# A change to a kernel

A Trainium2 kernel in raw Bass. Each change is traced through the code before it is run; then its result is given, and at the end why.

## The inputs

From the reference program:

~~~python
D_MODEL = 1024
BATCH = 1
SEQ = 128
DEPTH = 2
DEC_BATCH = 1
DEC_SEQ = 512
PAST_LEN = 128
GRID_W = 64
N_ATT_LAYERS = (DEPTH + 1) // 2
N_SSD_LAYERS = DEPTH // 2
EPS = 1e-6
MIX_W = D_MODEL
DA_HEADS = 4
DA_HD = 64
DA_QK_W = DA_HEADS * 2 * DA_HD
DA_V_W = DA_HEADS * 2 * DA_HD
POOL_W = MIX_W - DA_V_W
POOL_WINDOWS = (2, 4, 8, 16)
POOL_GROUPS = 4
POOL_GC = POOL_W // POOL_GROUPS
ATT_IN_W = 2 * DA_QK_W + DA_V_W + POOL_W
Q_BLOCK = 128
ROPE_THETA = 10000.0
ROPE_NF = DA_HD // 4
SSD_DI = 2 * D_MODEL
SSD_HEADDIM = 64
SSD_HEADS = SSD_DI // SSD_HEADDIM
SSD_GROUPS = 4
SSD_STATE = 128
SSD_CONV = 3
SSD_CHUNK = 128
SSD_XBC_W = SSD_DI + 2 * SSD_GROUPS * SSD_STATE
SSD_IN_W = SSD_DI + SSD_XBC_W + 2 * SSD_HEADS
D_FF = 2816
FFN_CONV = 3
kernel_name = "hybrid_diffusion_diffattn_pool_ssd_step"
~~~

The reference program's inputs, by name, type and shape:

~~~text
x_prompt: float32 [1, 128, 1024]
x_sample: float32 [1, 512, 1024]
cache_k: float32 [1, 1, 128, 4, 2, 64]
cache_v: float32 [1, 1, 128, 4, 128]
state_ssm_fwd: float32 [1, 1, 32, 64, 128]
state_ssm_bwd: float32 [1, 1, 32, 64, 128]
c: float32 [1, 1024]
c_ctx: float32 [1024]
ada_w: float32 [2, 1024, 6144]
ada_b: float32 [2, 6144]
norm_mix_g: float32 [2, 1024]
norm_ffn_g: float32 [2, 1024]
att_w_in: float32 [1, 1024, 2048]
att_lambda: float32 [1, 4, 64]
att_subln_g: float32 [1, 128]
pool_w: float32 [1, 4, 128, 128]
pool_scale: float32 [1, 512]
att_w_out: float32 [1, 1024, 1024]
ssd_w_in: float32 [1, 1024, 5184]
ssd_conv_w: float32 [1, 3, 3072]
ssd_conv_b: float32 [1, 3072]
ssd_dt_bias: float32 [1, 2, 32]
ssd_a_log: float32 [1, 2, 32]
ssd_d: float32 [1, 32]
ssd_norm_g: float32 [1, 2048]
ssd_w_out: float32 [1, 2048, 1024]
ffn_w_up: float32 [2, 1024, 5632]
ffn_conv_w: float32 [2, 3, 5632]
ffn_conv_b: float32 [2, 5632]
ffn_w_down: float32 [2, 2816, 1024]
final_norm_g: float32 [1024]
~~~

## The kernel

This version passes the check below. Parts that the changes do not touch are left out, as marked.

~~~python
import math
from contextlib import ExitStack
import numpy as np
import concourse.bass as bass
from concourse import mybir
F32 = mybir.dt.float32
F32R = mybir.dt.float32r
ALU = mybir.AluOpType
ACT = mybir.ActivationFunctionType
AXX = mybir.AxisListType.X
P = 128
D = 1024
KD = D // P
# ... lines 14 to 17 left out
HALVES = (slice(0, HALF), slice(HALF, W))
S0 = NP_ + 2
PADS = slice(NP_, S0)
# ... lines 21 to 34 left out
FFN_TILES = 2 * FT + 3 * KD
T_E = T_F0 + FFN_TILES
T_O = T_E + 40
T_F1 = T_O + 16
T_END = T_F1 + FFN_TILES
A_B, A_E, A_O = T_B, T_E, T_O
# ... lines 41 to 58 left out
N_PAR_DMA = sum((PARAM_AT[n_] + r_ - 1) // P - PARAM_AT[n_] // P + 1 for n_, r_ in PARAM_ROWS)
N_PAR_DMA_0 = sum(PARAM_AT[n_] < P for n_, r_ in PARAM_ROWS)
def att_schedule():
    after = {}
    def put(t, q, *ev):
        after.setdefault((t, q), []).append(ev)
# ... lines 65 to 91 left out
    after[(15, 3)] = after.get((15, 3), []) + [("pwin", 3, 0), ("pout", 3), ("out", 0), ("out", 1)] + \
        after.pop((16, 0)) + [("o_high", 3), ("o_low", 3), ("out", 2), ("pool", 3), ("p_low", 3)]
    out = []
    for t in range(16):
        for q in range(4):
            out.append(("mm", t, q))
            out += after.get((t, q), [])
# ... lines 99 to 128 left out
def ssd_schedule():
    after = {}
    def put(e, q, *ev):
        after.setdefault((e, q), []).append(ev)
# ... lines 133 to 135 left out
    for g in range(GROUPS):
# ... lines 137 to 155 left out
        if g == GROUPS - 1:
            for i, ks in ((6, (0, 1, 2, 3)), (10, (4, 5, 6)), (13, (7, 8, 9)), (16, (10, 11))):
                for k in ks:
# ... lines 159 to 164 left out
    for e in range(40):
        for q in range(2):
            out.append(("mm", e, q))
            out += sorted(after.pop((e, q), []), key=lambda ev: ev[1])
    for k in sorted(after):
        out += after[k]
# ... lines 171 to 182 left out
CS_LIST = [ev for ev in SSD if ev[0] in ("csb", "csf")]
# ... lines 184 to 186 left out
        self.eng, self.sem, self.n, self.off = eng, sem, 0, 0
# ... lines 188 to 200 left out
def build(nc, A, O):
    with ExitStack() as ctx:
# ... lines 203 to 248 left out
        raw = [fixed(f"raw{i}", [P, KD, P]) for i in range(4)]
        w_hi = [fixed(f"w_hi{i}", [P, KD, P], F32R) for i in range(2)]
# ... lines 251 to 325 left out
        w_hi.append(at("w_hi_x", [P, KD, P], F32R, x_tok_at)[0])
        w_lo.append(at("w_lo_x", [P, KD, P], F32R, x_tok_at + w_size)[0])
        assert 2 * w_size <= CHUNKS * 512 * 4
        T_X = T_O + 2
# ... lines 330 to 355 left out
        N_MID, N_ALL = CHUNKS * (GROUPS - 1), CHUNKS * GROUPS
# ... lines 357 to 373 left out
        h2_d, _end = h2("h2_d", 2, early_at)
        assert _end <= early_end
        H2_HI = ((h2_a, 0, 3), (h2_b, 3, 7))
        H2_LO = ((h2_c, 0, 5), (h2_d, 5, 7))
        H2_PADS = ((h2_a, 0, h2_c, 0, 0, 3), (h2_b, 0, h2_c, 3, 3, 5), (h2_b, 2, h2_d, 0, 5, 7))
        def h_at_k(n, k):
            if n == 3 and k < 7:
                hi, lo = (next(t[:, k - a_, 0:W] for t, a_, b_ in of if a_ <= k < b_) for of in (H2_HI, H2_LO))
                return hi, lo
            return h_hi[:, k, :], h_lo[:, k, :]
        scr_x = nc.dram_tensor("scr_x", (P, KD, W), F32, kind="Internal").ap()
        scr_acs = nc.dram_tensor("scr_acs", (CHUNKS, 64, P), F32, kind="Internal").ap()
        ps = ctx.enter_context(nc.psum_tensor("ps", [P, 8 * 512], F32))
        def acc(slot):
            at0 = 1024 * slot + 512 - HALF
            return ps[:, at0:at0 + W]
        def so_slot(m):
            return m % 4
        def so_done(m):
            return T_O + (4 * (m // 2) + 2 * (m % 2) + 2 if m >= 2 else 3 + m)
        def acc_wide(slot):
            at0 = 1024 * slot + 512 - HALF - 1
            return ps[:, at0:at0 + W + 2]
        def att_acc(t, half):
            at0 = 512 * ((2 * t + half + 1) % 3)
            return ps[:, at0:at0 + HALVES[half].stop - HALVES[half].start]
        def x_bank(c):
            return 4 if c % 2 == 0 else 2
        def prob_sum(h, j, c):
            return 29 + 2 * (j % 2) if c else 5 * (h % 2) + j
        def fin_bank(c):
            return (4, 6, 0, 2, 4)[c]
        def bank(b, n=512, o=0):
            return ps[:, 512 * b + o:512 * b + o + n]
        def sem(name):
            return ctx.enter_context(nc.semaphore(name))
        raw_in = [sem(f"raw_in{i}") for i in range(4)]
        ada0_in = [sem(f"ada0_in{i}") for i in range(5)]
        x_back_hi = sem("x_back_hi")
        ada_att_in = [sem(f"ada_att_in{i}") for i in range(2)]
        ada1_in = [sem(f"ada1_in{i}") for i in range(4)]
        consts_in, par_dma, x_dma, bcast_in, wdt_in, ones_done = (sem(n) for n in
                                                       ("consts_in", "par_dma", "x_dma", "bcast_in", "wdt_in", "ones_done"))
        x_chunk = [sem(f"x_chunk{c}") for c in range(CHUNKS)]
        par_dma2, hs_hi_done, hs_ready = sem("par_dma2"), sem("hs_hi_done"), sem("hs_ready")
        x_spilled, x_back, rope_in, ck_dma, cv_dma0, cv_dma1 = (sem(n) for n in (
            "x_spilled", "x_back", "rope_in", "ck_dma", "cv_dma0", "cv_dma1"))
        inv_in = sem("inv_in")
        k_stored, v_stored, acs_stored, st_in_dma, st_stored, fg_in = (sem(n) for n in (
            "k_stored", "v_stored", "acs_stored", "st_in_dma", "st_stored", "fg_in"))
        R_in, R_used = [sem("R_in0"), sem("R_in1")], sem("R_used")
        RM_in = [sem("RM_in0"), sem("RM_in1")]
        RL_in = [sem("RL_in0"), sem("RL_in1")]
        w_hi_done, w_split, mm_done = sem("w_hi_done"), sem("w_split"), sem("mm_done")
        acc_free_dve, acc_free_act = sem("acc_free_dve"), sem("acc_free_act")
        dve_step = sem("dve_step")
        act_step = sem("act_step")
        par_ps = sem("par_ps")
        par_done = sem("par_done")
        svec_done = sem("svec_done")
        memset_done = sem("memset_done")
        xt_ps = sem("xt_ps")
        xt_done = sem("xt_done")
        wdt_hi_done = sem("wdt_hi_done")
        lam_e = sem("lam_e")
        lam_dma = sem("lam_dma")
        abc_done = sem("abc_done")
        lam_s = sem("lam_s")
        sv_moved = sem("sv_moved")
        ada_mm = sem("ada_mm")
        ada_rows = sem("ada_rows")
        ada_cols = sem("ada_cols")
        mod_done = sem("mod_done")
        sq_added = sem("sq_added")
        y_added = sem("y_added")
        sq_ready = sem("sq_ready")
        ss_done = sem("ss_done")
        ms_done = sem("ms_done")
        root_done = sem("root_done")
        diag_done = sem("diag_done")
        rb_done = sem("rb_done")
        t_done = sem("t_done")
        gain_done = sem("gain_done")
        shift_hi = sem("shift_hi")
        shift_lo = sem("shift_lo")
        raw_ready = sem("raw_ready")
        ffn_v = sem("ffn_v")
        h_hi_done = sem("h_hi_done")
        h_ready = sem("h_ready")
        att_mm = sem("att_mm")
        half_done = sem("half_done")
        half_free = sem("half_free")
        att_free_act = sem("att_free_act")
        att_free_dve = sem("att_free_dve")
        q_roped = sem("q_roped")
        k_roped = sem("k_roped")
        smax = sem("smax")
        att_a = sem("att_a")
        o_sqd = sem("o_sqd")
        o_root = sem("o_root")
        o_dg = sem("o_dg")
        o_hi = sem("o_hi")
        pool_y = sem("pool_y")
        pool_hi = sem("pool_hi")
        g_ready = sem("mix_ready")
        ffn_id = sem("ffn_id")
        ffn_silu = sem("ffn_silu")
        hm_done = sem("hm_done")
        ffn_hi = sem("ffn_hi")
        f_ready = sem("ffn_ready")
        dtT_mm = sem("dtT_mm")
        dtT_copied = sem("dtT_copied")
        dt_xb = sem("dt_xb")
        dt_exp = sem("dt_exp")
        da_done = sem("da_done")
        acs_done = sem("acs_done")
        tot_w = sem("tot_w")
        acs_exp = sem("acs_exp")
        ssd_mm = sem("ssd_mm")
        ssd_free_act = sem("ssd_free_act")
        ssd_free_dve = sem("ssd_free_dve")
        conv_id = sem("conv_id")
        conv_silu = sem("conv_silu")
        xw_done = sem("xw_done")
        st_done = sem("st_done")
        seg_exp = sem("seg_exp")
        W_done = sem("W_done")
        y_done = sem("y_done")
        yn_hi = sem("yn_hi")
        y_ready = sem("y_ready")
        y_sqd = sem("y_sqd")
        y_ss = sem("y_ss")
        yr_ms = sem("yr_ms")
        yr_root = sem("yr_root")
        yr_dg = sem("yr_dg")
        yr_rb = sem("yr_rb")
        rbs_done = sem("rbs_done")
        fin_ps = sem("fin_ps")
        fin_y = sem("fin_y")
        so_x = sem("so_x")
        da_read = sem("da_read")
        pmat_in = sem("pmat_in")
        y_stored = [sem("y_stored0"), sem("y_stored1"), sem("y_stored2")]
        fin_root = sem("fin_root")
        block = ctx.enter_context(nc.Block())
        def pcol(name, i=0):
            return par[:, PARAM_AT[name] + i:PARAM_AT[name] + i + 1]
        def modc(layer, j, k, s):
            i = layer * 48 + j * 8 + k
            return mod[:, i, s:s + 1]
        def h_done(n, k):
            return h_ready, 8 * n + k + 1
        def rrow(n):
            return rbs if n else rrow_att
        def sums(n):
            return sums0[:, :] if n == 0 else sums_[:, :]
        def acc_free(a_):
            ends = acc_ends[a_]
            return (acc_free_act if ends[0] == "act" else acc_free_dve), ends[1]
        acc_ends, count = [], {"act": 0, "dve": 0}
        for a_ in range(A_F1 + FFN_TILES):
            who = "dve"
            if A_E <= a_ < A_O and (a_ - A_E) % 10 >= 6:
                who = "act"
            count[who] += 1
            acc_ends.append((who, count[who]))
        def dve_accs(a_):
            assert acc_ends[a_][0] == "dve"
            return acc_ends[a_][1]
# ... lines 543 to 579 left out
        def _(sp):
# ... lines 581 to 625 left out
            def load(slot, t, src, k=KD):
                if not (isinstance(t, int) and t < 4):
                    sp.wait_ge(w_split, t - 3)
                sp.dma_start(raw[slot][:, 0:k, :], src).then_inc(raw_in[slot], 16)
# ... lines 630 to 701 left out
            def ffn(l, t0):
                for p, (m0, n) in enumerate(PARTS):
                    first = 2 * m0 + 8 * p + t0
# ... lines 705 to 731 left out
            ffn(0, T_F0)
            def row_loads(n, d_):
                g, c = divmod(n, CHUNKS)
                if n == N_MID + 1:
                    sp.wait_ge(mm_done, T_E + 40)
                elif n >= 2:
                    sp.wait_ge(R_used, 2 * row_before(n) + 1 + d_)
                src = scr_acs[c, 32 * d_ + g * GH:32 * d_ + (g + 1) * GH, :]
                sp.dma_start(row_home(n)[:, d_, :, :], src.partition_broadcast(P)).then_inc(rows_in(n, d_)[0], 16)
            def state_loads(g):
                if g:
                    sp.wait_ge(ssd_mm, SSD_USE[("init", g - 1, 1)] + 1)
                for d_, name in enumerate(("state_ssm_fwd", "state_ssm_bwd")):
                    src = A[name][0, 0, g * GH:(g + 1) * GH].rearrange("(q r) p n -> (r p) q n", r=2)
                    sp.dma_start(st_in[:, d_, :, :], src).then_inc(st_in_dma, 16)
            def state_stores(g):
                for d_, name in enumerate(("new_state_fwd", "new_state_bwd")):
                    dst = O[name][0, 0, g * GH:(g + 1) * GH].rearrange("(q r) p n -> (r p) q n", r=2)
                    sp.wait_ge(*ssd_end(("stT", g, d_)))
                    sp.dma_start(dst, st_out[:, :, :]).then_inc(st_stored, 16)
            def beside(tile):
                for ev in SSD:
                    if SSD_TILE[ev] != tile:
                        continue
                    if ev[0] == "init" and ev[2] == 1 and ev[1] + 1 < GROUPS:
                        state_loads(ev[1] + 1)
                    if ev[0] == "yd":
                        n = CHUNKS * ev[1] + ev[2]
                        after = () if n == N_MID - 2 else (n + 1, n + 2) if n in (N_MID - 1, N_MID) else (n + 2,)
                        for i in after if n != N_MID - 1 else (n + 1,):
                            for d_ in range(2):
                                if i < N_ALL:
                                    row_loads(i, d_)
                    if ev[0] == "stT":
                        state_stores(ev[1])
            LEAD = 5
            for e in range(40):
                load(e % 4, T_E + e, w_ssd[:, :, ssd_col(e):ssd_col(e) + P])
                if e == 3:
                    sp.wait_ge(acc_free_dve, dve_accs(A_E - 1))
                    sp.dma_start(scr_x, xT[:, :, :]).then_inc(x_spilled, 16)
                if e == 4 + LEAD:
                    sp.wait_ge(*ssd_end(("acsT", 0, 1)))
                    sp.dma_start(scr_acs.rearrange("c h i -> h c i"),
                                 acsT.rearrange("p (c i) -> p c i", c=CHUNKS)).then_inc(acs_stored, 16)
                    sp.wait_ge(acs_stored, 16)
                    state_loads(0)
                    sp.wait_ge(da_read, 1)
                    for n in range(2):
                        for d_ in range(2):
                            row_loads(n, d_)
                beside(e - LEAD)
            for t in range(4):
                load(t, T_O + t, w_so[:, (t // 2) * 8:(t // 2) * 8 + 8, (t % 2) * P:(t % 2 + 1) * P])
                beside(40 + t - LEAD)
            for tile in range(40 + 4 - LEAD, max(SSD_TILE.values()) + 1):
                beside(tile)
            for j in range(4):
                if j == 2:
                    sp.wait_ge(*ssd_end(("yd", 3, 4)))
                    sp.wait_ge(st_stored, 128)
                    sp.wait_ge(mm_done, T_X + 1)
                    sp.dma_start(xT[:, :, :], scr_x).then_inc(x_back, 16)
                load(j, T_O + 4 + j, w_so[:, (j % 2) * 8:(j % 2) * 8 + 8, (2 + j // 2) * P:(3 + j // 2) * P])
            with sp.Fori(2, 4) as i:
                for j in range(4):
                    load(j, T_O + 4 * i + j, w_so[:, (j % 2) * 8:(j % 2) * 8 + 8, bass.ds((2 * i + j // 2) * P, P)])
            ffn(1, T_F1)
            sp.wait_ge(f_ready, 2 * FT)
            sp.dma_start(fg_bc[:, :], A["final_norm_g"].partition_broadcast(P)).then_inc(fg_in, 16)
            for c in range(CHUNKS):
                dst = O["y_prompt"][0] if c == 0 else O["y_sample"][0, (c - 1) * P:c * P, :]
                sp.wait_ge(fin_y, c + 1)
                sp.dma_start(dst, y_out[c % 3][:, :]).then_inc(y_stored[c % 3], 16)
            sp.wait_ge(y_stored[0], 32)
            sp.wait_ge(y_stored[1], 32)
            sp.wait_ge(y_stored[2], 16)
            sp.wait_ge(k_stored, 64)
            sp.wait_ge(v_stored, 64)
            sp.wait_ge(st_stored, 128)
# ... lines 812 to 818 stand in the diff
                    loads, before = (nc.snap(v, bass.OrderedEngineSet([pool.engine])) for v in (loads, before))
                pool.wait_ge(ones_done, 1)
                pool.wait_ge(raw_in[j], loads)
# ... lines 822 to 828 stand in the diff
                    pool.wait_ge(w_hi_done, 2 * t + (1 + n_))
# ... lines 830 to 845 stand in the diff
                    pool.wait_ge(st_done, CS_AT[("csf", GROUPS - 2, 3)] + 1)
                    split(t % 4, t, t // 4, KD, slot=2, after=T_O)
                else:
                    split(t % 4, t, t // 4, KD, after=T_O + 1 if t == T_O + 4 else None)
            splits(T_O + 8, T_END - 8)
            splits(T_END - 8, T_END, last)
        @block.tensor
        def _(pe):
            mm, tr = nc.tensor.matmul, nc.tensor.transpose
            def steps(slot, aslot, x_of, ks, first=True, last=True, n=KD, ready=None, after=None, halves=HALVES):
                out = acc(aslot)
                for k in ks:
                    if ready is not None:
                        ready(k)
                    x_hi, x_lo = x_of(k)
                    for i, (w, x) in enumerate(((w_hi, x_hi), (w_hi, x_lo), (w_lo, x_hi))):
                        for cols in halves:
                            ins = mm(out[:, cols], w[slot][:, k, :], x[:, cols],
                                     start=first and k == 0 and i == 0, stop=last and k == n - 1 and i == 2)
                    if after is not None:
                        after(k)
                return ins
            def h_of(n):
                return lambda k: h_at_k(n, k)
            def g_of(k):
                return g_hi[:, k, :], g_lo[:, k, :]
            def y_of(part):
                return lambda k: (y_hi[:, 8 * part + k, :], y_lo[:, 8 * part + k, :])
            def begin(t, a_):
                pe.wait_ge(w_split, t + 1)
                if isinstance(a_, int):
                    if a_ >= 2:
                        pe.wait_ge(*acc_free(a_ - 2))
            def h_wait(n):
                def ready(k):
                    if k == 0 and n in (1, 3):
                        pe.wait_ge(shift_lo, min(n + 1, 3))
                    if (n, k) == (3, 7):
                        pe.wait_ge(shift_lo, 4)
                    pe.wait_ge(*h_done(n, k))
                return ready
            def ada_steps(steps, b=None):
                for s in steps:
                    raw_, sv = ada_bufs(s)
                    pe.wait_ge(*ada_landed(s))
                    if s == 0:
                        pe.wait_ge(svec_done, 2)
                    elif s % 4 == 0 and b is None:
                        pe.wait_ge(mod_done, s // 4)
                    if s == 16:
                        pe.wait_ge(sv_moved, 1)
                    for k in range(2):
                        for q in range(4):
                            ins = mm(bank(6 if b is None else b, 2 * P)[32 * q:32 * q + 32, :], sv[:, 2 * (s % 4) + k, :],
                                     raw_[:, k, 2 * P * q:2 * P * (q + 1)],
                                     start=k == 0 and (s % 4 == 0 if b is None else s % 2 == 0),
                                     stop=k == 1 and (s % 4 == 3 if b is None else s % 2 == 1))
                    if b is None:
                        ins.then_inc(ada_mm, 1)
                return ins
            def ada_turn(m, b=6):
                pe.wait_ge(ada_rows, m + 1)
                for j in range(2):
                    ins = tr(bank(b, P, j * P), ada_row_of(m)[:, j * P:(j + 1) * P], ident)
                return ins
            def burst(m):
                ada_steps(range(4 * m, 4 * m + 4))
            def ss(n):
                pe.wait_ge(sq_added, 7 * n)
                for c in range(CHUNKS):
                    ins = mm(bank(7, 1, c), sums(n)[:, chunk_col(c):chunk_col(c) + P], ones[:, 0:1], start=True,
                             stop=True)
                ins.then_inc(ss_done, 1)
            def rb(src, pair=4):
                mm(bank(pair, P), ones[:, :], src[:, 0, :], start=True, stop=True)
                return mm(bank(pair + 1), ones[:, :], src[:, 1:CHUNKS, :], start=True, stop=True)
            def norm_rb(n):
                pe.wait_ge(diag_done, n + 1)
                rb(diag).then_inc(rb_done, 1)
            pe.wait_ge(consts_in, 16)
# ... lines 926 to 955 left out
            def out_first(ks):
                for k in ks:
# ... lines 958 to 960 left out
                    for half, cols in enumerate(HALVES):
                        if (k, half) == (OUT_FIRST[0], 1):
                            pe.wait_ge(half_free, 16)
                        for i, (w, x) in enumerate(((w_hi, g_hi), (w_hi, g_lo), (w_lo, g_hi))):
# ... lines 965 to 967 left out
            for ev in ATT:
                kind = ev[0]
                if kind == "mm":
# ... lines 971 to 983 left out
                    for k in range(4 * (q % 2), 4 * (q % 2) + 4):
# ... lines 985 to 990 left out
                        for i, (w, x) in enumerate(((w_hi, x_hi), (w_hi, x_lo), (w_lo, x_hi))):
# ... lines 992 to 1002 left out
                if kind == "S":
# ... lines 1004 to 1009 left out
                    for half in range(2 if j else 1):
                        k0, n = (P + half * (KEYS // 2), KEYS // 2) if j else (0, P)
                        for c in range(2):
                            rows = slice(HD * c, HD * c + HD)
# ... lines 1014 to 1092 left out
            def ffn(l, t0, a0):
                n_ = 2 * l + 1
                for p, (m0, n) in enumerate(PARTS):
                    tp, ap = t0 + 2 * m0 + 8 * p, a0 + 2 * m0 + 8 * p
# ... lines 1097 to 1101 left out
                    def pair(i, peeled):
                        for half in range(2):
# ... lines 1104 to 1107 left out
                            def row(k, half=half):
                                if half == 0 and k == 5:
                                    ss(n_)
                                if half == 1 and k == l:
                                    norm_rb(n_)
                            steps(half, half, h_of(n_), range(KD), ready=h_wait(n_) if begins and half == 0 else None,
                                  after=row if begins else None).then_inc(mm_done, 1)
# ... lines 1115 to 1153 left out
            def y_part(k, tiles=(0, 1)):
                pe.wait_ge(y_ready, k + 1)
                part = k // KD
                for m in tiles:
                    t = T_O + 2 * part + m
# ... lines 1159 to 1171 left out
            for ev in SSD:
                kind = ev[0]
                if kind == "mm":
                    _, e, q = ev
                    t = T_E + e
# ... lines 1177 to 1254 left out
                elif kind == "cb":
                    pe.wait_ge(conv_silu, 6 * g + 2)
                    b = ssd_begin(ev)
                    cols = slice(chunk_col(ev[2]), chunk_col(ev[2]) + P)
# ... lines 1259 to 1281 left out
                elif kind == "yo":
# ... lines 1283 to 1285 left out
                    cols = slice(chunk_col(c), chunk_col(c) + P)
# ... lines 1287 to 1307 left out
            def so_tile(m):
                for part in range(2):
# ... lines 1310 to 1318 left out
                    steps(part, so_slot(m), y_of(part), range(KD), first=part == 0, last=part == 1,
                          after=y_sums_row if (m, part) == (2, 0) else None).then_inc(mm_done, 1)
# ... lines 1321 to 1337 left out
        def _(act):
# ... lines 1339 to 1356 left out
            A_(sv_in[:, :, 0:2], svec[:, :, :], ACT.Copy).then_inc(svec_done, 1)
# ... lines 1358 to 1362 left out
            SEGS = ((0, slice(0, NP_)), (1, slice(S0, S0 + NS)))
# ... lines 1364 to 1366 left out
            def high(n, k):
                act.wait_ge(gain_done, n + 1)
                hi, _ = h_at_k(n, k)
                for s_, cols in SEGS:
                    ins = A_(hi[:, cols], xT[:, k, cols], ACT.Copy, scale=gain1[:, n, k, s_:s_ + 1])
                ins.then_inc(h_hi_done, 1)
            def shift_high(n, after):
                act.wait_ge(mod_done, after)
                i = (n // 2) * 48 + 24 * (n % 2)
                A_(h_hi[:, :, PADS], mod[:, i:i + 8, :], ACT.Copy).then_inc(shift_hi, 1)
# ... lines 1377 to 1379 left out
            for (s_, cols), done in zip(SEGS[::-1], (hs_hi_done, h_hi_done)):
                for k in range(KD):
                    A_(h_hi[:, k, cols], xT[:, k, cols], ACT.Copy, scale=gain1[:, 0, k, s_:s_ + 1]).then_inc(done, 1)
            shift_high(0, 2)
            def late_constants():
                act.wait_ge(wdt_in, 16)
                A_(wdt_hi[:, :, :], wdt[:, :, :], ACT.Copy).then_inc(wdt_hi_done, 1)
# ... lines 1387 to 1394 left out
            for ev in ATT:
# ... lines 1396 to 1410 left out
                if kind == "trk":
# ... lines 1412 to 1415 left out
                    A_(kT[h % 2][:, NP_ + NS:], bank(b, P, P), ACT.Copy)
                    A_(k_out[:, :], bank(b, P), ACT.Copy).then_inc(att_free_act, 1)
                elif kind == "trv":
# ... lines 1419 to 1422 left out
                    A_(v_tok[h % 2][:, 0:CHUNKS, :], bank(b, CHUNKS * P, 3 * P), ACT.Copy).then_inc(att_free_act, 1)
# ... lines 1424 to 1436 left out
                elif kind == "T":
# ... lines 1438 to 1440 left out
                    A_(attT[j % 2][:, 0:n, :], bank(b, n * P, 3 * P), ACT.Copy).then_inc(att_free_act, 1)
                elif kind == "PV":
# ... lines 1443 to 1447 left out
                    A_(o_sb[:, col:col + P], bank(b, P), ACT.Copy).then_inc(att_free_act, 1)
# ... lines 1449 to 1457 left out
                elif kind == "o_high":
                    h = ev[1]
                    act.wait_ge(*att_end(("rbO", h)))
                    A_(g_hi[:, h, :], o_nrm[:, :], ACT.Copy).then_inc(o_hi, 1)
                elif kind == "pool":
# ... lines 1463 to 1465 left out
                    A_(g_hi[:, 4 + pool_group(g), :], bank(b, W, 512 - HALF), ACT.Copy,
                       scale=pcol("pool_scale", pool_group(g))).then_inc(pool_hi, 1)
            def square(n, m, free, buf, before=False):
# ... lines 1469 to 1471 left out
                if isinstance(m, int) and m == 0:
                    act.wait_ge(ss_done, n)
                    buf = sums(n)
                else:
                    act.wait_ge(sq_added, 7 * (n - 1) if isinstance(m, int) and m < 2 else m + (7 * n - 9))
                A_(buf, xT_at(m), ACT.Square).then_inc(sq_ready, 1)
                if isinstance(m, int) and m == 7 and n in (1, 3):
                    high(n, 7)
            def xT_at(m):
                return xT[:, m, :] if isinstance(m, int) else xT[:, bass.ds(m, 1), :]
            act.wait_ge(g_ready, 8)
            act.wait_ge(att_mm, ATT_USE[("ada", 3)] + 1)
            A_(sv_ffn[:, :, :], sv_in[:, :, :], ACT.Copy).then_inc(sv_moved, 1)
            for m in range(8):
                if m % 4 == 0:
                    act.wait_ge((x_back, x_back_hi)[m // 4], 16)
                if m:
                    high(1, m - 1)
                if m == 7:
                    shift_high(1, 5)
                square(1, m, (acc_free_dve, dve_accs(A_B + m)), sq[m % 2][:, :])
            root(1)
            def param_at(row):
                return par[:, bass.ds(row, 1)] if not isinstance(row, int) else par[:, row:row + 1]
            def ffn(l, t0, a0):
                wc = PARAM_AT["ffn_conv_w"] + l * 132
                n_ = 2 * l + 1
                for p, (m0, n) in enumerate(PARTS):
                    tp, ap = t0 + 2 * m0 + 8 * p, a0 + 2 * m0 + 8 * p
                    f0 = FT * l + m0
                    def pair(i):
                        for half, buf in enumerate((cg, cv)):
                            act.wait_ge(ffn_v, 2 * i + (2 * f0 + half + 1))
                            m = i + (m0 + FT * half)
                            if half == 0:
                                if isinstance(i, int) and f0 == 0:
                                    pass
                                else:
                                    act.wait_ge(ffn_silu, i + f0)
                            elif not (isinstance(i, int) and f0 == 0):
                                act.wait_ge(hm_done, i + f0)
                            for s_, cols in ((0, slice(0, S0)), (1, slice(S0, W))):
                                b_ = 24 + 2 * half + s_
                                ins = A_(buf[:, cols], acc(half)[:, cols], ACT.Identity, bias=small[:, b_:b_ + 1],
                                         scale=param_at(m + (wc + 44)))
                            ins.then_inc(ffn_id, 1)
                        act.wait_ge(acc_free_dve, 2 * i + dve_accs(ap))
                        A_(sg[:, :], cg[:, :], ACT.Silu).then_inc(ffn_silu, 1)
                        act.wait_ge(hm_done, i + (f0 + 1))
                        dst = g_hi[:, i, :] if isinstance(i, int) else g_hi[:, bass.ds(i, 1), :]
                        A_(dst, hm[:, :], ACT.Copy).then_inc(ffn_hi, 1)
                    pair(0)
                    with act.Fori(1, n) as i:
                        pair(i)
                    if p == 2 and l == 0:
                        ad = ap + 2 * n
                        def down(i):
                            for half in range(2):
                                square(n_ + 1, 2 * i + half, (acc_free_dve, 2 * i + (dve_accs(ad) + half)), sq[half][:, :])
                        down(0)
                        with act.Fori(1, 4) as i:
                            down(i)
            ffn(0, T_F0, T_F0)
            root(2)
            for k in range(KD):
                act.wait_ge(t_done, k + 1)
                for s_, cols in SEGS:
                    ins = A_(h_hi[:, k, cols], tn[k % 2][:, cols], ACT.Identity, bias=modc(1, 0, k, s_))
                ins.then_inc(h_hi_done, 1)
            act.wait_ge(dtT_mm, 1)
            A_(dt_T[:, :], bank(6, W, 512 - HALF)[0:64, :], ACT.Copy).then_inc(dtT_copied, 1)
            act.wait_ge(x_spilled, 32)
            def ssd_wait(key):
                act.wait_ge(ssd_mm, SSD_USE[key] + 1)
                return 4 + SSD_USE[key] % 4
            def conv_row(name, i):
                return par[:, PARAM_AT[name] + i:PARAM_AT[name] + i + 1]
            def y_high(k):
                if k == 0:
                    act.wait_ge(mm_done, T_E + 40)
                act.wait_ge(*ssd_end(("yd", k // 4, 4)))
                A_(y_hi[:, k, :], yg[:, k, :], ACT.Copy, scale=pcol("ssd_norm_g", k)).then_inc(yn_hi, 1)
# ... lines 1554 to 1559 stand in the diff
            for ev in SSD:
                kind = ev[0]
                if kind == "mm":
                    _, e, q = ev
                    if q == 0:
                        continue
                    what, m = ssd_tile(e)
                    g, i = divmod(e, 10)
                    act.wait_ge(mm_done, T_E + e + 1)
                    if what == "z":
# ... lines 1570 to 1575 stand in the diff
                    if i == 2 and g:
                        act.wait_ge(*ssd_end(("trx", g - 1, 3, 1)))
                    if i > 2:
                        act.wait_ge(*ssd_end(("trx", g, i - 3, 1)))
# ... lines 1580 to 1585 stand in the diff
                g = ev[1]
                if kind == "ynorm":
                    y_high(ev[2])
                elif kind == "dtT":
                    act.wait_ge(dt_xb, 1)
                    step(A_(dt_e, dt_x, ACT.Abs))
                    step.wait()
                    A_(dt_e, dt_e, ACT.Exp, scale=-1.0).then_inc(dt_exp, 1)
                elif kind == "acsT":
                    act.wait_ge(tot_w, 1)
                    A_(eacs[:, :, :], acs[:, :, :], ACT.Exp)
                    A_(dec[:, :, :], dec[:, :, :], ACT.Exp)
                    A_(wst[:, :, :], wst[:, :, :], ACT.Exp).then_inc(acs_exp, 1)
                    for i in range(2):
                        b = ssd_wait(ev + (i,))
                        A_(acsT[:, 512 * i:512 + 128 * i], bank(b, 512 - 384 * i)[0:64, :], ACT.Copy
                           ).then_inc(ssd_free_act, 1)
                elif kind in ("trB", "trx"):
                    for i in range(2):
                        b = ssd_wait(ev + (i,))
                        cs = slice(1, CHUNKS) if i == 0 else slice(0, 1)
                        dst = b_tok[g % 2][:, cs, :] if kind == "trB" else \
                            x_tok[g % 2][:, cs, ev[2] * P:(ev[2] + 1) * P]
                        if g >= 2 and i == 0 and (kind == "trB" or ev[2] == 0):
                            act.wait_ge(*ssd_end(("yd", g - 2, 4)))
                            act.wait_ge(st_done, CS_AT[("csf", g - 2, 3)] + 1)
                        A_(dst, bank(b, P * (4 if i == 0 else 1)).rearrange("p (c n) -> p c n", n=P), ACT.Copy
                           ).then_inc(ssd_free_act, 1)
                elif kind == "init":
                    d_ = ev[2]
                    b = ssd_wait(ev)
                    if g:
                        act.wait_ge(ssd_mm, SSD_USE[("yo", g - 1, 4, 1)] + 1)
                    A_(st_f[1][:, :] if d_ == 0 else st_b[:, 3, :], bank(b), ACT.Copy).then_inc(ssd_free_act, 1)
                elif kind == "seg":
                    n = 5 * g + ev[2]
                    c = ev[2]
                    for d_ in range(2):
                        act.wait_ge(*rows_in(n, d_))
                        R_ = row_home(n)
                        for r in range(GH):
                            i = 32 * d_ + GH * g + r
                            ins = A_(R_[:, d_, r, :], R_[:, d_, r, :], ACT.Relu, bias=acs[:, c, i:i + 1], scale=-1.0)
                        step(ins)
                        step.wait()
                        A_(R_[:, d_, :, :], R_[:, d_, :, :], ACT.Exp, scale=-1.0).then_inc(seg_exp, 1)
                elif kind == "stT":
                    for d_ in range(2):
                        b = ssd_wait(ev + (d_,))
                        if g or d_:
                            act.wait_ge(st_stored, 16 * (2 * g + d_))
                        A_(st_out[:, :, :], bank(b).rearrange("p (q n) -> p q n", q=4), ACT.Copy
                           ).then_inc(ssd_free_act, 1)
            for k in range(12, 16):
                y_high(k)
            act.wait_ge(yr_ms, 1)
            A_(small[:, 8:13], small[:, 0:5], ACT.Sqrt).then_inc(yr_root, 1)
            act.wait_ge(x_back, 32)
            act.wait_ge(mod_done, ADA_LAST + 1)
            for hi, i, _, _, k0, k1 in H2_PADS:
                ins = A_(hi[:, i:i + k1 - k0, PADS], mod[:, 72 + k0:72 + k1, :], ACT.Copy)
            ins.then_inc(shift_hi, 1)
            for m in range(KD):
                square(3, m, (so_x, m + 1), sq[m % 2][:, :], before=m < 7)
                if m == 7:
                    A_(h_hi[:, 7, PADS], mod[:, 79, :], ACT.Copy).then_inc(shift_hi, 1)
            root(3)
            ffn(1, T_F1, A_F1)
            for c in range(CHUNKS):
                act.wait_ge(fin_ps, c + 1)
                step(A_(x_sq[:, :], bank(fin_bank(c), D), ACT.Square, accum_out=small[:, 16 + c:17 + c]))
                step.wait()
                A_(small[:, 8 + c:9 + c], small[:, 16 + c:17 + c], ACT.Sqrt, bias=small[:, 63:64], scale=1.0 / D
                   ).then_inc(fin_root, 1)
        @block.vector
        def _(dve):
            tt, ts, stt, cp = nc.vector.tensor_tensor, nc.vector.tensor_scalar, nc.vector.scalar_tensor_tensor, \
                nc.vector.tensor_copy
            step = Steps(dve, dve_step)
            RANGES = ((0, slice(0, NP_)), (1, slice(S0, S0 + NS)))
# ... lines 1666 to 1688 left out
            def gain(n, after):
                ks = slice(0, KD)
                dve.wait_ge(mod_done, after)
# ... lines 1692 to 1694 left out
                stt(gain1[:, n, ks, :], mod[:, c0 + ks.start:c0 + ks.stop, :], 1.0,
                    bc(par[:, g0 + ks.start:g0 + ks.stop], 2, 2), ALU.add, ALU.mult).then_inc(gain_done, 1)
# ... lines 1697 to 1702 left out
            def add_square(n, m, buf):
                dve.wait_ge(sq_ready, m + (8 * n - 7))
                if not (isinstance(m, int) and m == 1):
# ... lines 1706 to 1730 left out
            def scale(slot, n):
                step(tt(acc(slot), acc(slot), rrow(n)[:, :], ALU.mult))
                step.wait()
            def side_pads(slot):
                step(cp(acc_wide(slot)[:, 0:W + 2:W + 1], acc(slot)[:, PADS]))
# ... lines 1736 to 1784 left out
            def pool_in(p_, half):
                t, buf = 12 + p_, pb_in[p_ % 3]
                src = att_acc(t, half)
                if half == 0:
                    if p_ == 1:
                        dve.wait_ge(*att_end(("trk", 3)))
                        dve.wait_ge(*att_end(("trv", 3)))
                        for buf_ in pb_in[1:]:
                            for a_, b_ in ((0, 8), (8 + NP_, 152), (152 + NS, 672)):
                                step(nc.vector.memset(buf_[:, a_:b_], 0.0))
# ... lines 1795 to 1967 left out
            def col(t_, m):
                return t_[:, m, :] if isinstance(m, int) else t_[:, bass.ds(m, 1), :]
            def residual(l, j, m, slot):
                for s_, cols in RANGES:
                    if isinstance(m, int):
# ... lines 1973 to 1976 left out
                    ins = stt(x_, acc(slot)[:, cols], gate, x_, ALU.mult, ALU.add)
# ... lines 1978 to 1996 left out
            def ffn(l, t0, a0):
                wc, bc_ = PARAM_AT["ffn_conv_w"] + l * 132, PARAM_AT["ffn_conv_b"] + l * 44
                n_ = 2 * l + 1
# ... lines 2000 to 2004 left out
                root_row(n_)
                for p, (m0, n) in enumerate(PARTS):
                    tp, ap = t0 + 2 * m0 + 8 * p, a0 + 2 * m0 + 8 * p
# ... lines 2008 to 2010 left out
                    def pcol_at(r):
                        return par[:, r:r + 1] if isinstance(r, int) else par[:, bass.ds(r, 1)]
                    def pair(i):
                        for half, buf in enumerate((cg, cv)):
                            m = i + (m0 + FT * half)
                            dve.wait_ge(mm_done, 2 * i + (tp + half + 1))
                            if isinstance(i, int) and (p, i, half) == (0, 0, 0):
                                row(n_)
                            scale(half, n_)
                            side_pads(half)
                            nw = nws[:, m:m + 1] if isinstance(m, int) else nws[:, bass.ds(m, 1)]
# ... lines 2022 to 2029 left out
                            if l == 0 and isinstance(i, int) and half == 0:
                                mod_evac(ADA_FFN[p][0])
                        dve.wait_ge(ffn_silu, i + (f0 + 1))
                        if not (isinstance(i, int) and f0 == 0):
# ... lines 2034 to 2047 left out
                    def down(i):
                        for half in range(2):
                            dve.wait_ge(mm_done, 2 * i + (td + half + 1))
                            residual(l, 5, 2 * i + half, half)
                            if l == 0 and isinstance(i, int) and half == 0:
# ... lines 2053 to 2057 left out
                            if l == 0 and p == 2 and not isinstance(i, int):
                                add_square(n_ + 1, 2 * i + (half - 1), sq[1 - half])
# ... lines 2060 to 2064 left out
                if l == 0:
                    add_square(n_ + 1, 7, sq[1])
# ... lines 2067 to 2145 left out
            for ev in SSD:
# ... lines 2147 to 2197 left out
                elif kind in ("csb", "csf"):
# ... lines 2199 to 2201 left out
                    if CS_LIST.index(ev) + 1 < len(CS_LIST):
                        after = CS_LIST[CS_LIST.index(ev) + 1]
                        if after[1] == g:
                            weigh(after)
# ... lines 2206 to 2360 left out
~~~

## The check

Each version is built for the chip and then run in the instruction-level simulator with its race detector on. The run must end, and the outputs must be finite and agree with the reference within bounds. A version can fail by a data race, a semaphore race, a deadlock, NaN or inf, wrong values, a read of memory that it has not written, or a refusal by the build. The simulator fills memory that was never written with NaN and refuses most reads of bytes that still belong to an earlier tile.

## Change 1, to the kernel above

~~~diff
--- before.py
+++ after.py
@@ -812,7 +812,7 @@
         @block.gpsimd
         def _(pool):
             nc.gpsimd.memset(ones[:, :], 1.0).then_inc(ones_done, 1)
-            def split(j, t, i, k, slot=None, after=None):
+            def split(j, t, i, k, slot=None, after=None, rounded=False):
                 slot = j % 2 if slot is None else slot
                 loads, before = 16 * (i + 1), t - 1 if after is None else after
                 if not isinstance(t, int):
@@ -822,7 +822,7 @@
                 if not (isinstance(t, int) and t < 2):
                     pool.wait_ge(mm_done, before)
                 cuts = ((0, k // 2), (k // 2, k))
-                for a_, b_ in cuts:
+                for a_, b_ in () if rounded else cuts:
                     nc.gpsimd.tensor_scalar(w_hi[slot][:, a_:b_, :], raw[j][:, a_:b_, :], 1.0, None, ALU.mult
                                             ).then_inc(w_hi_done, 1)
                 for n_, (a_, b_) in enumerate(cuts):
@@ -830,16 +830,18 @@
                     ins = nc.gpsimd.tensor_tensor(w_lo[slot][:, a_:b_, :], raw[j][:, a_:b_, :],
                                                   w_hi[slot][:, a_:b_, :].bitcast(F32), ALU.subtract)
                 ins.then_inc(w_split, 1)
-            def splits(t0, t1, k=KD):
+            def splits(t0, t1, k=KD, rounded=False):
                 with pool.Fori(t0 // 4, t1 // 4) as i:
                     for j in range(4):
-                        split(j, 4 * i + j, i, k)
+                        split(j, 4 * i + j, i, k, rounded=rounded)
             last = PARTS[2][1]
             for j in range(4):
                 split(j, j, 0, KD)
             splits(4, T_E - 8)
             splits(T_E - 8, T_E, last)
-            splits(T_E, T_O)
+            for t in range(T_E, T_E + 4):
+                split(t % 4, t, t // 4, KD, rounded=t >= T_E + 2)
+            splits(T_E + 4, T_O, rounded=True)
             for t in range(T_O, T_O + 8):
                 if t == T_X:
                     pool.wait_ge(*ssd_end(("yd", GROUPS - 2, CHUNKS - 1)))
@@ -1554,6 +1556,12 @@
                 if k >= 3:
                     act.wait_ge(y_added, k - 2)
                 A_(y_squares(k), yg[:, k, :], ACT.Square).then_inc(y_sqd, 1)
+            def round_ahead(t):
+                if t >= T_O:
+                    return
+                act.wait_ge(raw_in[t % 4], 16 * (t // 4 + 1))
+                for ks in (slice(0, KD // 2), slice(KD // 2, KD)):
+                    A_(w_hi[t % 2][:, ks, :], raw[t % 4][:, ks, :], ACT.Copy).then_inc(w_hi_done, 1)
             def conv_buf(e):
                 g, i = divmod(e, 10)
                 return bT[g % 2] if i == 0 else cT[g % 2] if i == 1 else cx
@@ -1570,6 +1578,7 @@
                         if e == 36:
                             act.wait_ge(ssd_mm, SSD_USE[("yd", GROUPS - 2, 3)] + 1)
                         A_(yg[:, m, :], acc(e % 2), ACT.Silu).then_inc(acc_free_act, 1)
+                        round_ahead(T_E + e + 2)
                         continue
                     if i < 2 and g >= 2:
                         act.wait_ge(*ssd_end(("yd", g - 2, 4)))
@@ -1580,6 +1589,7 @@
                     buf = conv_buf(e)
                     A_(buf[:, :], acc(e % 2), ACT.Identity, bias=conv_row("ssd_conv_b", m),
                        scale=conv_row("ssd_conv_w", 24 + m)).then_inc(conv_id, 1)
+                    round_ahead(T_E + e + 2)
                     act.wait_ge(acc_free_dve, dve_accs(A_E + e))
                     A_(buf[:, :], buf[:, :], ACT.Silu).then_inc(conv_silu, 1)
                     continue
~~~

### Trace

1. The hunks in order.
- Hunk 1: pool's `split` gains `rounded`; same buffers `raw`, `w_hi`, `w_lo`.
- Hunk 2: with `rounded`, the two `tensor_scalar` writes of `w_hi[slot]` and their two increments of `w_hi_done` disappear from pool.
- Hunk 3: `splits(T_E, T_O)` becomes four static splits, `T_E`, `T_E + 1` unrounded and `T_E + 2`, `T_E + 3` rounded, then a rounded loop to `T_O`.
- Hunk 4: ACT gains `round_ahead(t)`: wait on `raw_in[t % 4]`, two Copies into `w_hi[t % 2]`, each incrementing `w_hi_done`.
- Hunks 5 and 6: `round_ahead(T_E + e + 2)` after the z Silu and after the conv Identity of tile e.

2. Who rounds each tile. ACT at e = 0 rounds `T_E + 2`, at e = 1 `T_E + 3`, at e = 20 `T_E + 22`, at e = 37 `T_E + 39` = `T_O - 1`. At e = 38 and 39 `t >= T_O` returns. Each of the 38 rounded tiles is covered once. The total of `w_hi_done` is unchanged: two per tile, so after tile t it stands at 2t + 2. Counts close.

3. Operand legality. Each Copy reads fp32 `raw[t % 4][:, ks, :]` in SBUF and writes F32R `w_hi` in SBUF, 4 x 128 = 512 elements a partition. ScalarE may read and write SBUF, and a plain copy is among its operations. Both halves of KD = 8 are covered by `slice(0, 4)` and `slice(4, 8)`, matching pool's `cuts`. No space grows.

4. Does ACT overwrite `w_hi[t % 2]` while tile t - 2 is still in use? For t = `T_E + 2`, tile `T_E` is the old tenant. ACT has passed `act.wait_ge(mm_done, T_E + e + 1)` = `T_E + 1`, so PE has finished tile `T_E`. PE began it after `pe.wait_ge(w_split, t + 1)`, and that increment rides on pool's last subtract of the tile. Is the first half's subtract also done? Pool's queue is strict FIFO, and each core does its share in order, so the last instruction's all-core completion follows the earlier share. This place closes.

5. Does SP overwrite `raw[t % 4]` under ACT? The load of tile t + 4 waits `sp.wait_ge(w_split, t - 3)` with its own index, so `w_split >= t + 1`. Pool raises that only after `pool.wait_ge(w_hi_done, 2 * t + (1 + n_))` for n_ = 0 and 1. For tiles whose increments all come from ACT in sequence, 2t + 2 means both Copies have completed. The reuse is gated in the steady stretch.

6. Steady stretch: can ACT's increments run ahead of pool's wait harmfully? For t = `T_E + 22`, pool awaits 2t + 1 and 2t + 2. The producer of both is ACT, whose queue is FIFO; later increments only raise the count past values already earned. The wait is sound there.

7. The hand-back at `T_O`. Pool's first own increment for `T_O` follows its waits for `T_O - 1` up to 2(`T_O` - 1) + 2 = 2`T_O`. Every ACT increment has been observed before pool increments again. The hand-back closes.

8. The hand-over at `T_E + 2`, where no such wait exists. Write H = 2`T_E`. Pool's tile `T_E` takes the count from H to H + 2. Pool's tile `T_E + 1` should take it to H + 4, and its subtracts wait for H + 3 and H + 4. ACT's tile `T_E + 2` should take it to H + 6. The question is whether ACT's first two increments must follow pool's two for `T_E + 1`.

9. ACT's waits before that Copy, at e = 0 (a conv tile, as `i < 2` and `buf = conv_buf(e)` show): `mm_done >= T_E + 1`, then `raw_in`. The first says PE finished tile `T_E`, which needed `w_split >= T_E + 1`, that is, pool's split of tile `T_E` only. Pool's split of `T_E + 1` comes after that in pool's queue. It needs only `raw_in` and `mm_done >= t - 1` = `T_E`. It need not have finished its rounding when ACT passes.

10. Can the other ACT wait supply the edge? `raw_in` for `T_E + 2` comes from a load gated by `w_split >= T_E - 1`, earlier still. The `x_spilled` wait reaches a DMA issued after load 3, whose gate is `w_split >= T_E`. Neither implies pool's `T_E + 1` work. PE's `begin` for `T_E + 1` would imply it, but that tile's `mm_done` is one beyond the value ACT awaits at e = 0. No printed line orders the two.

11. Follow the bad order. Pool has finished `T_E`, count H + 2, and its `tensor_scalar` on `w_hi[1]` is still running. ACT completes both Copies into `w_hi[0]`, raising the count to H + 4. Pool's `wait_ge(w_hi_done, 2 * t + 1)` = H + 3 and the next, H + 4, are now satisfied by ACT's increments for a different tile. The subtract of `T_E + 1` may then read `w_hi[1]` with no completed producer known. The wait is met by different increments on two engines, which is a semaphore race at the hand-over.

12. Does queue order on pool rescue the wait? For same-core partitions perhaps, since each Q7 core takes instructions in order. That concerns the bytes, not the count: the semaphore still has unordered increments from ACT and pool, and a wait either can meet. Typical timing may let pool get ahead during PE's tile `T_E`, but that is luck of durations, not an edge.

13. Remaining place: deadlock. ACT at tile e now needs load e + 2, which SP issues after `beside(e + 1 - LEAD)` = `beside(e - 4)`, events of tiles before e. At e = 8 it needs load 10, behind SP's wait for `("acsT", 0, 1)` at its e = 9; the tile of that event is in left-out lines, so it is not judged. The loads themselves need `w_split` of tiles before e. No cycle is shown.

14. Weighing. Buffers, counts, the steady stretch and the hand-back hold. The only fault is the missing order between pool's two increments for `T_E + 1` and ACT's two for `T_E + 2` on `w_hi_done`. It lies in the dependency graph whatever the timing, so a race detector should report it at the first rounded tile. The forecast is a semaphore race.

Verdict before the run: it fails with a semaphore race (chance of passing: 14 in 100).

### Result

The version failed with a semaphore race.

~~~text
SemaphoreRace: Activation (I-11351) increments semaphore 150:w_hi_done from 188 to 189 and is not ordered after Pool (I-1355)'s wait for it >= 187, which can be met by Pool (I-1352) (incremented it to 187) and also by this update: on hardware the wait may pass after either.
~~~

## Trying a fix

Steps 8 to 11 found this fault. With `T_E` = 92, Pool's I-1352 and its wait for 187 belong to tile 93; Activation's 188 to 189 is the first `round_ahead` Copy, for tile 94. `w_split` >= 94 before that Copy supplies the missing order.

~~~diff
--- before.py
+++ after.py
@@ -1560,4 +1560,6 @@
                 if t >= T_O:
                     return
+                if t == T_E + 2:
+                    act.wait_ge(w_split, t)
                 act.wait_ge(raw_in[t % 4], 16 * (t // 4 + 1))
                 for ks in (slice(0, KD // 2), slice(KD // 2, KD)):
~~~

Pool raises `w_split` to 94 only after both waits of tile 93, so every ACT increment follows them. Pool's split of tile 93 needs its load and PE's tile 91, nothing from ACT's tile 94, so the wait closes no cycle. No count changes. The remaining risk is SP's wait for `("acsT", 0, 1)` before load 10, whose place lies in left-out lines, but `4 + LEAD` makes an early tile likely. Chance of passing: 86 in 100.

The patched version passed the check.

The run confirms that the wait orders ACT's increments and that no deadlock arises in the simulator; the patched version was not run on a chip. The patch cures the fault. Waiting on `w_split` also holds ACT's first Copy behind Pool's subtracts of tile 93, where `w_hi_done` >= 188 would do, so that one overlap is given up. The forecast's early place for `("acsT", 0, 1)` was a guess at left-out lines, marked as likely.

## Why change 1 failed

The deciding rule comes from the message and from how a wait for at least a count is judged: an increment that the wait did not count, and by which it can also be met, must be ordered after the wait, or after the increments that it counted. ACT's first increment had neither order. In the original kernel only Pool incremented `w_hi_done`, in its own queue order.

Harm on a chip is unclear. A wait passed early protects a subtract whose cores wrote the same partitions themselves, and the Trainium skill's GPSIMD Engine Reference states its stale read for partitions that a different core wrote; not run.

The trace in hindsight. The forecast was right, and by the real cause. Steps 8 to 11 decided it. The simulated order was the harmless one, since Pool's two increments had already landed, so step 11's early order was a possibility, not what ran. Step 10 could not see the other 16 of `x_spilled`, which ACT waits to reach 32; the message settles that no edge comes through it. Step 13 left the deadlock doubt open on left-out lines. The patched version keeps those loads and waits, so its pass closes the doubt for the simulator.

To carry over. When increments of one counting semaphore move from one engine to another partway through a sequence, check at the hand-over tile that the new engine's first increment is ordered after every wait that still counts the old engine's, or after the increments which that wait counts.
